# A change to a kernel

A Trainium2 kernel in Tile. Each change is traced through the code before it is run; then its result is given, and at the end why.

## The inputs

From the reference program:

~~~python
D_MODEL = 1024
BATCH = 1
SEQ = 256
DEPTH = 2
CHUNK = 64
Q_BLOCK = 128
N_A_LAYERS = (DEPTH + 1) // 2
N_B_LAYERS = DEPTH - N_A_LAYERS
A_HEADS = 16
A_HEAD_DIM = D_MODEL // A_HEADS
B_HEADS = 16
NOPE_DIM = 64
ROPE_DIM = 32
V_DIM = 64
Q_RANK = 768
KV_RANK = 256
ROPE_THETA = 10000.0
N_EXPERTS = 16
N_GROUPS = 4
EXPERTS_PER_GROUP = N_EXPERTS // N_GROUPS
GROUP_SCORE_TOP = 2
TOP_K = 2
D_EXPERT = 512
EPS = 1e-6
kernel_name = "fox_mla_yoco_grouped_moe_adaln"
_drawn_inputs = setup_inputs
def setup_inputs(seed: int = 0) -> dict:
    key = jax.random.key(seed)
    ks = iter(jax.random.split(key, 40))
    f32 = jnp.float32
    D = D_MODEL
    def w(shape, fan_in, gain=1.0):
        return gain * fan_in ** -0.5 * jax.random.normal(next(ks), shape, f32)
    def gain(shape):
        return 1.0 + 0.05 * jax.random.normal(next(ks), shape, f32)
    def small(shape, s):
        return s * jax.random.normal(next(ks), shape, f32)
    x = jax.random.normal(next(ks), (BATCH, SEQ, D), f32)
    c = jax.random.normal(next(ks), (BATCH, D), f32)
    offset = jax.random.randint(next(ks), (BATCH, 1), 0, 4096, dtype=jnp.int32)
    positions = (jnp.arange(SEQ, dtype=jnp.int32)[None, :] + offset).astype(jnp.int32)
    return {
        "x": x,
        "c": c,
        "positions": positions,
        "a_norm_g": gain((N_A_LAYERS, D)),
        "a_w_in": w((N_A_LAYERS, D, 3 * D + A_HEADS), D),
        "a_b_f": jax.random.uniform(next(ks), (N_A_LAYERS, A_HEADS), f32, 1.0, 5.0),
        "a_w_o": w((N_A_LAYERS, D, D), D),
        "kv_norm_g": gain((D,)),
        "kv_w_mod": w((D, 2 * D), D, 0.5),
        "kv_b_mod": small((2 * D,), 0.02),
        "kv_w_down": w((D, KV_RANK + ROPE_DIM), D),
        "kv_latent_g": gain((KV_RANK,)),
        "kv_w_up": w((KV_RANK, B_HEADS * (NOPE_DIM + V_DIM)), KV_RANK),
        "b_norm_g": gain((N_B_LAYERS, D)),
        "b_w_dq": w((N_B_LAYERS, D, Q_RANK), D),
        "b_q_norm_g": gain((N_B_LAYERS, Q_RANK)),
        "b_w_uq": w((N_B_LAYERS, Q_RANK, B_HEADS * (NOPE_DIM + ROPE_DIM)), Q_RANK),
        "b_w_o": w((N_B_LAYERS, B_HEADS * V_DIM, D), B_HEADS * V_DIM),
        "w_mod": w((DEPTH, D, 6 * D), D, 0.5),
        "b_mod": small((DEPTH, 6 * D), 0.02),
        "ffn_norm_g": gain((DEPTH, D)),
        "router_w": w((D, N_EXPERTS), D),
        "router_bias": small((N_EXPERTS,), 0.01),
        "exp_w_gate": w((DEPTH, N_EXPERTS, D, D_EXPERT), D),
        "exp_w_up": w((DEPTH, N_EXPERTS, D, D_EXPERT), D),
        "exp_w_down": w((DEPTH, N_EXPERTS, D_EXPERT, D), D_EXPERT),
        "final_norm_g": gain((D,)),
    }
def setup_inputs(seed=0):
    import zlib
    import numpy as np
    out = dict(_drawn_inputs(seed))
    spreads = {}
    factors = {'kv_norm_g': 4.281,
     'kv_b_mod': 5.277,
     'kv_latent_g': 4.096,
     'b_norm_g': 8.0,
     'b_q_norm_g': 8.0}
    for name, (base, spread) in spreads.items():
        noise = np.random.default_rng([zlib.crc32(name.encode()), seed]).standard_normal(out[name].shape)
        drawn = base * np.exp(spread * noise) if base else spread * noise
        out[name] = __import__('jax').numpy.asarray(drawn.astype(out[name].dtype))
    for name, factor in factors.items():
        out[name] = (out[name] * factor).astype(out[name].dtype)
    return out
~~~

## The kernel

This version passes the check below. Parts that the changes do not touch are left out, as marked.

~~~python
import math
from contextlib import ExitStack
import numpy as np
import concourse.bass as bass
import concourse.tile as tile
from concourse import mybir
from concourse._compat import with_exitstack
import concourse._compat as _compat
def _warn_once_fixed(msg, *args, **kwargs):
    kwargs.pop("level", None)
    pass
_compat.warn_once_per_call_stack = _warn_once_fixed
_compat.log.warn_once_per_call_stack = _warn_once_fixed
try:
    import concourse.bass as _b
# ... lines 16 to 25 left out
D = 1024
S = 256
T = S // 128
H = 16
HD = 64
ROPE = 32
QR = 768
KVR = 256
E = 16
EG = 4
F = 512
EPS = 1e-6
# ... lines 38 to 45 stand in the diff
for _k, _w in _PACK:
    _AT[_k] = (_n, _n + _w)
    _n += _w
NPACK = _n
@with_exitstack
def trunk_kernel(ctx, tc, A, out):
    nc = tc.nc
    V, SC, PL, PE = nc.vector, nc.scalar, nc.gpsimd, nc.tensor
    cst = ctx.enter_context(tc.tile_pool(name="cst", bufs=1))
    big = ctx.enter_context(tc.tile_pool(name="big", bufs=1))
    wk = ctx.enter_context(tc.tile_pool(name="wk", bufs=2))
    sm = ctx.enter_context(tc.tile_pool(name="sm", bufs=4))
    wp = ctx.enter_context(tc.tile_pool(name="wp", bufs=NB))
    psp = ctx.enter_context(tc.tile_pool(name="psp", bufs=1, space=bass.MemoryType.PSUM))
# ... lines 60 to 67 stand in the diff
    def moe_items(l):
        items = []
        for i in range(E // 2):
            for nm in ("g", "u"):
                w = A["exp_w_gate" if nm == "g" else "exp_w_up"]
                for c in range(2):
                    for e in range(2):
                        r = w[l, 2 * i + e].rearrange("(p k) n -> p k n", k=8)
                        items.append(((nm, l, i, c, e), r[:, 4 * c:4 * c + 4, :]))
            for c in range(2):
                for e in range(2):
# ... lines 79 to 84 stand in the diff
            plan(*it)
            while n < min(len(side), int((i + 1) * per + 1e-6)):
                plan(*side[n])
                n += 1
        for it in side[n:]:
            plan(*it)
    W0, W1, KVM = A["w_mod"][0], A["w_mod"][1], A["kv_w_mod"]
    for it in mod_unit("sc1_0", W0, D) + mod_unit("sh1_0", W0, 0):
        plan(*it)
# ... lines 94 to 110 stand in the diff
    r = A["b_w_dq"][0].rearrange("(p k) n -> p k n", k=8)
    u = A["kv_w_up"].rearrange("(p k) (a n) -> p k a n", k=2, a=2)
    q = A["b_w_uq"][0].rearrange("(p k) n -> p k n", k=6)
    for j in range(4):
        plan(("dq", j), r[:, 2 * j:2 * j + 2, :])
    def kvu(g):
        return ("kvu", g), u[:, :, :, 256 * g:256 * g + 256]
    plan(*kvu(0))
    for j in range(3):
        plan(("uqr", j), q[:, 2 * j:2 * j + 2, D:D + 512])
    main = []
    for g in range(4):
# ... lines 123 to 171 stand in the diff
            _, name, j = key
            w = get(key)
            if j == 0:
                macc[name] = big.tile([128, D], F32, name="macc", bufs=2)
            acc = macc[name]
            for kk in range(2):
                k = 2 * j + kk
                if k == 0:
# ... lines 180 to 188 stand in the diff
    nc.sync.dma_start(pack, A["pack"])
    def pk(name):
        return pack[:, _AT[name][0]:_AT[name][1]]
    x = cst.tile([128, T, D], F32, name="x")
# ... lines 193 to 202 stand in the diff
    lgcol, qgcol, bf, rbias = pk("lg"), pk("qg"), pk("bf"), pk("rb")
    iop = cst.tile([128, 128], I32, name="iop")
    nc.gpsimd.iota(iop, pattern=[[1, 128]], base=0, channel_multiplier=-1)
    ident = cst.tile([128, 128], F32, name="ident")
    V.tensor_scalar(ident, iop, 0.0, None, op0=ALU.is_equal)
    ones = cst.tile([128, 256], F32, name="ones")
    V.memset(ones, 1.0)
    strictb = cst.tile([128, 128], BF16, name="strictb")
    V.tensor_scalar(strictb, iop, 0.0, None, op0=ALU.is_gt)
    onesb = cst.tile([128, 128], BF16, name="onesb")
    V.memset(onesb, 1.0)
# ... lines 214 to 230 left out
    V.tensor_scalar(fMB, pmh, 80.0, None, op0=ALU.is_equal)
# ... lines 232 to 234 left out
    V.tensor_scalar(fB, fA, -1.0, 1.0, op0=ALU.mult, op1=ALU.add)
# ... lines 236 to 240 left out
    SC.activation(cact, pk("ccol"), AF.Silu)
# ... lines 242 to 245 left out
    for i, f in enumerate(INV_FREQ):
        nc.gpsimd.memset(invf[:, i:i + 1], float(f))
    def rotary():
# ... lines 249 to 253 left out
        for _ in range(2):
            V.tensor_scalar(rn, ang, 1.0 / (2 * math.pi), 12582912.0, op0=ALU.mult, op1=ALU.add)
            V.tensor_scalar(rn, rn, 12582912.0, None, op0=ALU.subtract)
            for cpart in TWO_PI:
                V.scalar_tensor_tensor(ang, rn, -cpart, ang, op0=ALU.mult, op1=ALU.add)
# ... lines 259 to 261 left out
        V.tensor_tensor(cosT, cosT, cosT, op=ALU.mult)
        V.tensor_scalar(cosT, cosT, -2.0, 1.0, op0=ALU.mult, op1=ALU.add)
    finish_at = {}
    M = {}
    def fin_col(name, b, bias, gain=None):
        acc = macc.pop(name)
        r_ = cst.tile([128, 8], F32, name="c_" + name)
        ps = bank(b)
        for k in range(8):
            PE.matmul(ps[:, k:k + 1], acc[:, k::8], ones[:, 0:1], start=True, stop=True)
        V.tensor_tensor(r_, ps[:, 0:8], bias, op=ALU.add)
# ... lines 273 to 284 stand in the diff
            PE.matmul(ps, ones[:, 0:128], acc[:, 512 * h:512 * h + 512], start=True, stop=True)
            SC.activation(g_[:, 512 * h:512 * h + 512], ps, AF.Copy)
        M[name] = g_
    def fin_router(l, G, sh, b):
        rwG = wk.tile([128, 8, E], F32, name="rwG", bufs=1)
        V.tensor_tensor(rwG, rw, M[G][:, :, None].to_broadcast([128, 8, E]), op=ALU.mult)
        ps = bank(b)
        for k in range(8):
            PE.matmul(ps[:, 0:E], M[sh][:, k:k + 1].to_broadcast([128, 128]), rw[:, k, :], start=k == 0, stop=k == 7)
        zc = wk.tile([128, E], F32, name="zc", bufs=1)
        V.tensor_copy(zc, ps[:, 0:E])
        M["router", l] = (rwG, zc)
    def split(src, lo_eng):
        dims = src.shape[1:]
        n_ = 1
        for d_ in dims:
            n_ *= d_
        hi = big.tile([128, 512], F32R, name="wh", bufs=4)
        lo = big.tile([128, 512], F32R, name="wl", bufs=4)
        def view(t_):
            v_ = t_[:, :n_]
# ... lines 306 to 311 left out
        SC.activation(hi, src, AF.Copy)
        lo_eng.tensor_tensor(lo, src, hi.bitcast(F32), op=ALU.subtract)
# ... lines 314 to 318 left out
    def rstd(xn, t):
        ss = sm.tile([128, 2], F32, name="ss")
        rs = sm.tile([128, 1], F32, name="rs")
        for h in range(2):
            cs = slice(512 * h, 512 * h + 512)
            SC.activation(xn[:, t, cs], x[:, t, cs], AF.Square, accum_out=ss[:, h:h + 1])
        V.tensor_tensor(rs, ss[:, 0:1], ss[:, 1:2], op=ALU.add)
        V.tensor_scalar(rs, rs, 1.0 / D, EPS, op0=ALU.mult, op1=ALU.add)
        PL.tensor_tensor(rs, rs, mhalf[:, 0:1], op=ALU.pow)
        return rs
    def normalise():
        xn = big.tile([128, T, D], F32, name="xn", tag="o8")
        rs = [rstd(xn, t) for t in range(T)]
        for t in range(T):
            V.tensor_scalar(xn[:, t, :], x[:, t, :], rs[t], None, op0=ALU.mult)
        return xn, rs
    def turn(src, stride, nk, outs, banks):
        for kk in range(0, nk, 2):
            ps = bank(banks[(kk // 2) % len(banks)])
            for k in (kk, kk + 1):
                for t in range(T):
                    o = (k - kk) * 256 + t * 128
                    PE.transpose(ps[:, o:o + 128], src[:, t, k::stride], ident)
            psv = ps.rearrange("p (a b) -> p a b", a=2)
            for dst, G, sh, pair in outs:
                d_ = dst[kk // 2]
                if G is None:
                    if kk % 4:
                        V.tensor_copy(d_, psv)
                    else:
                        SC.activation(d_, psv, AF.Copy)
                    continue
                hf = wk.tile([128, 2, S], F32, name="hf", tag="t2", bufs=3) if pair else d_
                for i, k in enumerate((kk, kk + 1)):
                    if i:
                        V.tensor_scalar(hf[:, i], psv[:, i], G[:, k:k + 1],
                                        None if sh is None else sh[:, k:k + 1], op0=ALU.mult,
                                        **({} if sh is None else {"op1": ALU.add}))
                    elif sh is None:
                        SC.activation(hf[:, i], psv[:, i], AF.Copy, scale=G[:, k:k + 1])
                    else:
                        SC.activation(hf[:, i], psv[:, i], AF.Identity, scale=G[:, k:k + 1], bias=sh[:, k:k + 1])
                if pair:
                    SC.activation(d_[:, 0], hf, AF.Copy)
                    (PL if kk % 4 else V).tensor_tensor(d_[:, 1], hf, d_[:, 0].bitcast(F32), op=ALU.subtract)
    def parts(name, nk=8):
        t_ = big.tile([128, 2, nk, S], F32R, name=name, tag="h16")
        return t_, [t_[:, :, kk:kk + 2, :] for kk in range(0, nk, 2)]
    SL = (slice(0, 128), slice(128, 384))
    def att_scores(hl, qa, ka, mask, scale, b):
# ... lines 369 to 375 stand in the diff
            V.tensor_tensor_reduce(y[:, SL[i]], ps[:, SL[i]], mask[:, 128 - 128 * i:256], scale=1.0, scalar=-3.0e38,
                                   op0=ALU.add, op1=ALU.max, accum_out=m[:, i:i + 1])
        V.tensor_scalar(m, m, -scale, None, op0=ALU.mult)
        for i in range(2):
            SC.activation(y[:, SL[i]], y[:, SL[i]], AF.Exp, scale=scale, bias=m[:, i:i + 1],
                          accum_out=s_[:, i:i + 1])
        V.reciprocal(s_, s_)
        for i in range(2):
            V.tensor_scalar(y[:, SL[i]], y[:, SL[i]], s_[:, i:i + 1], None, op0=ALU.mult)
        return y
    def att_turn(h, y, b):
# ... lines 387 to 393 stand in the diff
            SC.activation(pT, ps[:, 0:384], AF.Copy)
        return pT
    def att_pv(pTs, v, dst, b):
        ps = bank(b)
        for pr in range(2):
            for e in range(2):
                hl = 2 * pr + e
                d_ = ps[64 * e:64 * e + 64, 256 * pr:256 * pr + 256]
                PE.matmul(d_, v[:, 0, 64 * hl:64 * hl + 64], pTs[hl][:, 0:256], start=True, stop=False)
            for e in range(2):
                hl = 2 * pr + e
                d_ = ps[64 * e:64 * e + 64, 256 * pr + 128:256 * pr + 256]
                PE.matmul(d_, v[:, 1, 64 * hl:64 * hl + 64], pTs[hl][:, 256:384], start=False, stop=True)
        SC.activation(dst, ps.rearrange("p (a b) -> p a b", a=2), AF.Copy)
    def attention(mask, scale, proj, name, gname):
        oT = big.tile([128, 8, S], F32, name="oT", tag="o8")
# ... lines 410 to 413 left out
        def turns():
            for hl in range(4):
                pTs[hl] = att_turn(hl, ys.pop(hl), 4 + hl % 2)
        def pv(g, b):
            att_pv([pTs.pop(hl) for hl in range(4)], qkv[g][2], oT[:, 2 * g:2 * g + 2, :], b)
# ... lines 419 to 426 left out
        ohl = big.tile([128, 2, 8, S], F32R, name="ohl", tag="h16")
        def osplit(a, b, eng):
            SC.activation(ohl[:, 0, a:b, :], oT[:, a:b, :], AF.Copy)
            eng.tensor_tensor(ohl[:, 1, a:b, :], oT[:, a:b, :], ohl[:, 0, a:b, :].bitcast(F32), op=ALU.subtract)
        for g in range(3):
            osplit(2 * g, 2 * g + 2, PL if g == 1 else V)
        pieces = [(t, half) for t in range(T) for half in range(2)]
        accs = {p_: bank(b) for p_, b in zip(pieces, (0, 7, 1, 6))}
        ws = {}
        for hp in range(8):
            if hp == 6:
# ... lines 438 to 443 stand in the diff
                    for t in range(T):
                        mm3(accs[t, half], [ohl[:, j, hp, 128 * t:128 * t + 128] for j in range(2)], ws[hp, half],
                            hp == 0, False)
            if hp < 6 and hp % 2:
                done((name, hp // 2))
        for t, half in pieces:
            for hp in (6, 7):
                mm3(accs[t, half], [ohl[:, j, hp, 128 * t:128 * t + 128] for j in range(2)], ws[hp, half],
                    False, hp == 7)
# ... lines 453 to 459 stand in the diff
        V.tensor_scalar(dst[0:64, 0:4:2, :], src[0:64], scale, None, op0=ALU.mult)
        SC.activation(dst[0:64, 1:4:2, :], src[64:128], AF.Copy, scale=scale)
    R = slice(64, 96)
    def new_qkv(keys=True):
        qa = big.tile([128, 4, S], F32, name="qa", bufs=2)
        ka = big.tile([128, 4, S], F32, name="ka", bufs=2) if keys else None
        v = big.tile([128, T, 256], F32, name="v", bufs=2)
        return qa, ka, v
    ring = {"n": 0}
# ... lines 469 to 475 stand in the diff
            for c in range(2):
                ps = bank(2 + 2 * t + c)
                for kk in range(4):
                    PE.transpose(ps[:, 128 * kk:128 * kk + 128], x[:, t, 4 * c + kk::8], ident)
                xT = big.tile([128, 4, 128], F32, name="xT", tag="wh", bufs=4)
                if c:
                    V.tensor_copy(xT, ps.rearrange("p (k q) -> p k q", k=4))
                else:
                    SC.activation(xT, ps.rearrange("p (k q) -> p k q", k=4), AF.Copy)
# ... lines 485 to 490 stand in the diff
            V.scalar_tensor_tensor(zz[:, t, :], z[t][:, 0:E], rs[t], zc, op0=ALU.mult, op1=ALU.add)
        sc = wk.tile([128, T, E], F32, name="rsc", bufs=1)
        SC.activation(sc, zz, AF.Sigmoid)
        xst = big.tile([128, 2, T, D], F32R, name="xs", tag="h16")
        xs = {(j, t): xst[:, j, t, :] for j in range(2) for t in range(T)}
        for t in range(T):
            SC.activation(xs[0, t], xn[:, t, :], AF.Copy)
            for h, eng in enumerate((PL, V if t else PL)):
                cs_ = slice(512 * h, 512 * h + 512)
                eng.tensor_tensor(xs[1, t][:, cs_], xn[:, t, cs_], xs[0, t][:, cs_].bitcast(F32), op=ALU.subtract)
        TG = T * 4
        sel = wk.tile([128, TG, EG], F32, name="rsel", bufs=1)
        V.tensor_tensor(sel.rearrange("p (t g) e -> p t (g e)", t=T), sc,
                        rbias[:, None, :].to_broadcast([128, T, E]), op=ALU.add)
# ... lines 505 to 508 left out
        V.tensor_tensor(ce, other, mine, op=ALU.is_equal)
        V.tensor_tensor(cm, other, mine, op=ALU.is_gt)
        V.tensor_tensor(ce, ce, U[:, None, :, :].to_broadcast([128, TG, EG, EG]), op=ALU.mult)
        V.tensor_tensor(cm, cm, ce, op=ALU.add)
        rank = wk.tile([128, TG, EG], F32, name="rrank", bufs=1)
        V.tensor_reduce(rank, cm, axis=AX.X, op=ALU.add)
        duo = wk.tile([128, TG, EG], F32, name="rduo", bufs=1)
        V.scalar_tensor_tensor(duo, rank, 2.0, sel, op0=ALU.is_lt, op1=ALU.mult)
        gs = wk.tile([128, T, 4], F32, name="rgs", bufs=1)
        g8 = gs.rearrange("p t g -> p (t g)")
        V.tensor_reduce(g8, duo, axis=AX.X, op=ALU.add)
        gm = wk.tile([128, T], F32, name="rgm", bufs=1)
        V.tensor_reduce(gm, gs, axis=AX.X, op=ALU.max)
        V.tensor_tensor(gs, gs, gm[:, :, None].to_broadcast([128, T, 4]), op=ALU.is_equal)
        V.tensor_tensor(gs, gs, first[:, None, :].to_broadcast([128, T, 4]), op=ALU.mult)
        V.tensor_reduce(gm, gs, axis=AX.X, op=ALU.max)
# ... lines 525 to 534 left out
        V.scalar_tensor_tensor(pos, pp[:, 0:32].rearrange("p (t e) -> p t e", t=T), 1.0, mask,
                               op0=ALU.add, op1=ALU.mult)
        P = [big.tile([128, E, CAP], F32R, name="P", tag="ka", bufs=2) for t in range(T)]
# ... lines 538 to 543 left out
        V.tensor_tensor(comb, sc, mask, op=ALU.mult)
        wsum = wk.tile([128, T], F32, name="rwsum", bufs=1)
        V.tensor_reduce(wsum, comb, axis=AX.X, op=ALU.add)
# ... lines 547 to 553 left out
        V.tensor_reduce(cmax, cnt, axis=AX.X, op=ALU.max)
# ... lines 555 to 558 left out
        cs = wk.tile([128, E // 2], F32, name="rcs", bufs=1)
        yh = big.tile([128, 2, D], F32R, name="yh", tag="o8")
        XG, PT = {}, {}
        def pair(t, i):
            return P[t][:, 2 * i:2 * i + 2, :].rearrange("p e s -> p (e s)")
        def fold(i, ps, k0):
            for kk in range(4):
                k = k0 + kk
                src = ps[:, 128 * kk:128 * kk + 128]
                if kk % 2:
                    V.tensor_scalar(XG[i][:, k, :], src, G[:, k:k + 1], sh[:, k:k + 1],
                                    op0=ALU.mult, op1=ALU.add)
                else:
                    SC.activation(XG[i][:, k, :], src, AF.Identity, scale=G[:, k:k + 1], bias=sh[:, k:k + 1])
        def gather_rows(i):
            rows = big.tile([128, D], F32, name="rows", tag="qa", bufs=2)
            XG[i] = big.tile([128, 8, 128], F32, name="XG", tag="qa", bufs=2)
            for half in range(2):
                cs_ = slice(512 * half, 512 * half + 512)
                ps = bank(4 + half)
                for n in range(4):
                    PE.matmul(ps, pair(n // 2, i), xs[n % 2, n // 2][:, cs_], start=n == 0, stop=n == 3)
                if half:
                    V.tensor_copy(rows[:, cs_], ps)
                else:
                    SC.activation(rows[:, cs_], ps, AF.Copy)
            for half in range(2):
                ps = bank(2 + half)
                for kk in range(4):
                    PE.transpose(ps[:, 128 * kk:128 * kk + 128], rows[:, 4 * half + kk::8], ident)
                fold(i, ps, 4 * half)
        def gather(i, half, b):
            ps = bank(b)
            if half == 0:
                XG[i] = big.tile([128, 8, 128], F32, name="XG", tag="qa", bufs=2)
            for kk in range(4):
                k = 4 * half + kk
# ... lines 596 to 601 left out
            fold(i, ps, 4 * half)
        def slots(i, b):
# ... lines 604 to 609 left out
            PT[i] = wk.tile([128, T, 128], F32R, name="PT")
            V.tensor_copy(PT[i], ps[:, 0:256].rearrange("p (t q) -> p t q", t=T))
            for e in range(2):
                V.tensor_copy(cs[64 * e:64 * e + 64, i:i + 1], ps[64 * e:64 * e + 64, 256 + e:257 + e])
# ... lines 614 to 625 left out
        acc = {}
        def scatter(i, halves=(0, 1)):
            for half in halves:
                for t in range(T):
                    if i == 0:
                        acc[t, half] = bank(2 * t + half)
                    for j in range(2):
                        PE.matmul(acc[t, half], PT[i][:, t, :], yh[:, j, 512 * half:512 * half + 512],
                                  start=i == 0 and j == 0, stop=i == E // 2 - 1 and j == 1)
        gather_rows(0)
        regs = None
        for i in range(E // 2):
            pg = wide("g", i, 4)
            sg = wk.tile([128, F], F32, name="sg", tag="t2", bufs=3)
# ... lines 640 to 646 stand in the diff
            a = wk.tile([128, F], F32, name="act", tag="t2", bufs=3)
            V.scalar_tensor_tensor(a, sg, cs[:, i:i + 1], pu, op0=ALU.mult, op1=ALU.mult)
            if i:
                scatter(i - 1)
            pa = bank(4)
            for k in range(4):
                PE.transpose(pa[:, 128 * k:128 * k + 128], a[:, k::4], ident)
            aT = wk.tile([128, 4, 128], F32, name="aT", tag="t2", bufs=3)
            pav = pa.rearrange("p (a b) -> p a b", a=4)
            SC.activation(aT[:, 0:2], pav[:, 0:2], AF.Copy)
            V.tensor_copy(aT[:, 2:4], pav[:, 2:4])
            if i < E // 2 - 1:
                gather(i + 1, 0, 5)
            for half in range(2):
                py = bank(6 + half)
                cs_ = slice(512 * half, 512 * half + 512)
                for e in range(2):
                    get(("d", l, i, half, e))
                for k in range(4):
                    for e in range(2):
                        PE.matmul(py[64 * e:64 * e + 64, :], aT[:, k, 64 * e:64 * e + 64],
                                  live["d", l, i, half, e][:, k, :], start=k == 0, stop=k == 3)
                for e in range(2):
                    done(("d", l, i, half, e))
                if half == 0 and i < E // 2 - 1:
# ... lines 672 to 678 stand in the diff
            scatter(E // 2 - 1, (half,))
            cs_ = slice(512 * half, 512 * half + 512)
            for t in range(T):
                V.tensor_tensor(x[:, t, cs_], x[:, t, cs_], acc[t, half], op=ALU.add)
        vmax = nc.values_load(cmaxi[0:1, 0:1], min_val=0, max_val=S)
        with tc.If(vmax > CAP):
            rest = wk.tile([128, T, E], F32, name="rrest", bufs=1)
            V.tensor_scalar(rest, pos, float(CAP), None, op0=ALU.is_gt)
            V.tensor_tensor(rest, rest, comb, op=ALU.mult)
            xr = big.tile([128, T, D], F32, name="xr", tag="o8")
            for t in range(T):
                V.tensor_tensor(xr[:, t, :], xs[0, t].bitcast(F32), xs[1, t].bitcast(F32), op=ALU.add)
            hT = [big.tile([128, 2, S], F32, name="hT", tag="wl", bufs=4) for _ in range(4)]
            turn(xr, 8, 8, [(hT, G, sh, False)], (0, 1, 2, 3))
            for e in range(E):
                ve = nc.values_load(cnti[0:1, e:e + 1], min_val=0, max_val=S)
                with tc.If(ve > CAP):
                    for t in range(T):
                        ps2 = {}
                        for nm, b in (("g", 0), ("u", 1)):
                            ps2[nm] = bank(b)
                            w = A["exp_w_gate" if nm == "g" else "exp_w_up"][l, e].rearrange("(p k) n -> p k n", k=8)
                            for c in range(4):
                                wt = big.tile([128, 2, F], F32, name="wt", tag="qa", bufs=2)
# ... lines 703 to 707 left out
                        sg = wk.tile([128, F], F32, name="sg", tag="t2", bufs=3)
                        SC.activation(sg, ps2["g"], AF.Silu)
                        a = wk.tile([128, F], F32, name="act", tag="t2", bufs=3)
# ... lines 711 to 713 left out
                            PE.transpose(pa[:, 128 * k:128 * k + 128], a[:, k::4], ident)
                        aT = wk.tile([128, 4, 128], F32, name="aT", tag="t2", bufs=3)
                        V.tensor_copy(aT, pa.rearrange("p (a b) -> p a b", a=4))
                        py = [bank(3), bank(4)]
                        w = A["exp_w_down"][l, e].rearrange("(p k) n -> p k n", k=4)
                        for k in range(4):
                            wt = big.tile([128, D], F32, name="wt", tag="qa", bufs=2)
                            nc.sync.dma_start(wt, w[:, k, :])
                            for half in range(2):
                                PE.matmul(py[half], aT[:, k, :], wt[:, 512 * half:512 * half + 512],
                                          start=k == 0, stop=k == 3)
# ... lines 725 to 736 stand in the diff
    mods()
    fin_col("sc1_0", 6, bcol[0][:, 1, :], pk("ga"))
    fin_col("sh1_0", 6, bcol[0][:, 0, :])
    h2, h2p = parts("h2")
    turn(xn, 8, 8, [(h2p, M["sc1_0"], M["sh1_0"], True)], (0, 1, 2, 3))
    pf = bank(6)
    for c in range(2):
        wfs = split(get("wf")[:, 4 * c:4 * c + 4, :], V)
        for kk in range(4):
            k = 4 * c + kk
            mm3(pf[0:96, 0:256], [w_[:, kk, :] for w_ in wfs], [h2[:, j, k, :] for j in range(2)], k == 0, k == 7)
    done("wf")
    zf = wk.tile([128, S], F32, name="zf", bufs=1)
    ef = wk.tile([128, S], F32, name="ef", bufs=1)
    V.tensor_scalar(zf[R], pf[R, 0:256], bf[R], None, op0=ALU.add)
# ... lines 752 to 754 left out
    V.scalar_tensor_tensor(zf[R], zf[R], 0.0, ef[R], op0=ALU.min, op1=ALU.subtract)
    V.tensor_tensor_scan(ef[R], ones[R, 0:256], zf[R], 0.0, op0=ALU.mult, op1=ALU.add)
    def proj_a(g, part, qkv):
        if part == 0:
            qa, ka, v = new_qkv()
            V.tensor_scalar(qa[R, :, :], ef[R, None, :].to_broadcast([32, 4, S]), fA[R], fB[R],
                            op0=ALU.mult, op1=ALU.add)
            for hl in range(4):
                h = 4 * g + hl
                V.tensor_scalar(ka[R, hl, :], ef[R], fMA[R, h:h + 1], fMB[R, h:h + 1], op0=ALU.mult, op1=ALU.add)
            for j, dst, scl in ((0, qa, HD ** -0.5), (1, ka, 1.0)):
                ps = ring_bank()
                w = get(("in", g, j))
                for blk in range(2):
                    for c in range(2):
                        ws = split(w[:, 4 * c:4 * c + 4, 128 * blk:128 * blk + 128], PL)
# ... lines 771 to 777 left out
        ps = [ring_bank(), ring_bank()]
        w = get(("in", g, 2))
        for c in range(4):
            ws = split(w[:, 2 * c:2 * c + 2, :], PL)
            for kk in range(2):
                k = 2 * c + kk
                for t in range(T):
                    mm3(ps[t][:, 0:256], [h2[:, i, k, 128 * t:128 * t + 128] for i in range(2)],
                        [w_[:, kk, :] for w_ in ws], k == 0, k == 7)
        done(("in", g, 2))
# ... lines 788 to 798 stand in the diff
    hk = [big.tile([128, 2, 2, S], F32R, name="hk", tag=("qa", "ka")[i % 2], bufs=2) for i in range(4)]
    h2, h2p = parts("h2")
    turn(xn, 8, 8, [(hk, M["sc_kv"], M["sh_kv"], True), (h2p, M["sc1_1"], M["sh1_1"], True)], (0, 1, 2, 3))
    def rms_small(srcs, n, dst):
        sq = sm.tile([128, len(srcs)], F32, name="sq")
        o = 0
        for i, s_ in enumerate(srcs):
            w_ = s_.shape[-1]
            SC.activation(dst[:, o:o + w_], s_, AF.Square, accum_out=sq[:, i:i + 1])
            o += w_
        for i in range(1, len(srcs)):
            V.tensor_tensor(sq[:, 0:1], sq[:, 0:1], sq[:, i:i + 1], op=ALU.add)
        V.tensor_scalar(sq[:, 0:1], sq[:, 0:1], 1.0 / n, EPS, op0=ALU.mult, op1=ALU.add)
        nc.gpsimd.tensor_tensor(sq[:, 0:1], sq[:, 0:1], mhalf[:, 0:1], op=ALU.pow)
        o = 0
        for s_ in srcs:
            w_ = s_.shape[-1]
            V.tensor_scalar(dst[:, o:o + w_], s_, sq[:, 0:1], None, op0=ALU.mult)
            o += w_
    ckv = wk.tile([128, T, KVR], F32, name="ckv", tag="t2", bufs=3)
# ... lines 819 to 821 left out
    for k in range(8):
        ws = split(get(("kvd", k // 4))[:, k % 4, :], PL if k % 2 else V)
# ... lines 824 to 836 left out
    V.tensor_tensor(krr[:, :, 16:32], krr[:, :, 16:32], tr[:, :, 1], op=ALU.add)
# ... lines 838 to 844 left out
    cq = big.tile([128, T, QR], F32, name="cq", tag="o8")
    pq = [(bank(0), bank(1)), (bank(2), bank(3))]
    for k in range(8):
        for j, n in ((0, 512), (1, 256)):
            ws = split(get(("dq", k // 2))[:, k % 2, 512 * j:512 * j + n], V if j == 0 and k % 2 else PL)
# ... lines 850 to 855 left out
    def kv_part(g):
        qa, ka, v = new_qkv(g < 2)
        if g < 2:
            kas.append(ka)
# ... lines 860 to 865 left out
        wn, wv = split(w[:, :, 0, :], PL), split(w[:, :, 1, :], PL)
# ... lines 867 to 885 left out
    qr = [big.tile([128, 512], F32, name="qr", tag="yb", bufs=2) for t in range(T)]
    pr_ = [bank(0), bank(1)]
    for j in range(3):
        for kk in range(2):
            k = 2 * j + kk
            ws = split(get(("uqr", j))[:, kk, :], PL if kk else V)
# ... lines 892 to 894 left out
    for t in range(T):
        src = pr_[t].rearrange("p (h a r) -> p h a r", h=H, a=2)
        dst = qr[t].rearrange("p (h a r) -> p h a r", h=H, a=2)
        tmp = wk.tile([128, 512], F32, name="qt", tag="t2", bufs=3).rearrange("p (h a r) -> p h a r", h=H, a=2)
        cb = cosT[:, t, None, None, :].to_broadcast([128, H, 2, 16])
        sb_ = sinT[:, t, None, None, :].to_broadcast([128, H, 2, 16])
        V.tensor_tensor(dst, src, cb, op=ALU.mult)
        V.tensor_tensor(tmp, src, sb_, op=ALU.mult)
        V.tensor_tensor(dst[:, :, 0], dst[:, :, 0], tmp[:, :, 1], op=ALU.subtract)
        V.tensor_tensor(dst[:, :, 1], dst[:, :, 1], tmp[:, :, 0], op=ALU.add)
    def proj_b(g, part, qkv):
# ... lines 906 to 918 left out
        ps = ring_bank()
        w = get(("uq", g))
        for blk in range(2):
            for c in range(2):
                ws = split(w[:, 3 * c:3 * c + 3, 128 * blk:128 * blk + 128], PL)
                for kk in range(3):
                    k = 3 * c + kk
                    mm3(ps[:, 256 * blk:256 * blk + 256], [w_[:, kk, :] for w_ in ws],
                        [cqT[:, i, k, :] for i in range(2)], k == 0, k == 5)
        done(("uq", g))
# ... lines 929 to 943 stand in the diff
    parts, rest = [], 2.0 * math.pi
    for _ in range(3):
        e = math.floor(math.log2(rest))
        q = 2.0 ** (e - 7)
        p = math.floor(rest / q) * q
        parts.append(p)
        rest -= p
    parts.append(float(np.float32(rest)))
    return parts
TWO_PI = _two_pi_parts()
_INS = ["x", "positions", "a_w_in", "a_w_o", "kv_w_mod", "kv_w_down", "kv_w_up", "b_w_dq", "b_w_uq", "b_w_o",
        "w_mod", "b_mod", "exp_w_gate", "exp_w_up", "exp_w_down", "final_norm_g"]
def kernel(**inputs):
    import concourse.bacc as _bacc
    from concourse.bass_utils import run_bass_kernel_spmd as _run
    inputs = {k: np.asarray(v) for k, v in inputs.items()}
    nc = _bacc.Bacc("TRN2", target_bir_lowering=False, num_devices=1)
    arrays, args = {}, {}
    def add(name, a):
        a = np.ascontiguousarray(a)
        arrays[f"in_{name}_dram"] = a
        args[name] = nc.dram_tensor(f"in_{name}_dram", a.shape, mybir.dt.from_np(a.dtype), kind="ExternalInput").ap()
# ... lines 966 to 968 left out
    def cols(v):
        return v.reshape(-1, 128, v.shape[-1] // 128).transpose(1, 0, 2).reshape(128, -1)
    wf = inputs["a_w_in"][0][:, 3 * D:].reshape(128, 8, H)
    bf = inputs["a_b_f"][0].reshape(H, 1)
    z = np.zeros((128, 1), np.float32)
    small = {
        "ccol": cols(inputs["c"]),
        "bcol0": cols(inputs["b_mod"][0].reshape(6, D)),
        "bcol1": cols(inputs["b_mod"][1].reshape(6, D)),
        "kvb": cols(inputs["kv_b_mod"].reshape(2, D)),
# ... lines 979 to 981 left out
        "gb": cols(inputs["b_norm_g"]),
# ... lines 983 to 989 left out
    for name in _INS:
# ... lines 991 to 995 left out
        add(name, a)
    add("pack", np.concatenate([small[k] for k, _ in _PACK], axis=1))
    add("w_f", np.concatenate([np.zeros((128, 8, 64), np.float32), wf, wf], axis=2).reshape(128, 8 * 96))
    out = nc.dram_tensor("out_0_dram", (1, S, D), F32, kind="ExternalOutput").ap()
# ... lines 1000 to 1003 left out
~~~

## The check

Each version is built for the chip and then run in the instruction-level simulator with its race detector on. The run must end, and the outputs must be finite and agree with the reference within bounds. A version can fail by a data race, a semaphore race, a deadlock, NaN or inf, wrong values, a read of memory that it has not written, or a refusal by the build. The simulator fills memory that was never written with NaN and refuses most reads of bytes that still belong to an earlier tile. Tile gives a tile its slot at its first write; tiles of one tag take their slots in the order in which the code first writes them, while other ready work may be reordered; a deadlock over slots is found when the kernel is built.

## Change 1, to the kernel above

~~~diff
--- before.py
+++ after.py
@@ -38,8 +38,7 @@
 CAP = 64
 NEG = -1.0e30
 NB = 10
-NEARLY = 16
-NMID = 12
+SPAT = (10, 11, 12, 13)
 _PACK = [("ccol", 8), ("bcol0", 48), ("bcol1", 48), ("kvb", 16), ("ga", 8), ("gf0", 8), ("gf1", 8), ("gb", 8),
          ("gkv", 8), ("lg", 2), ("qg", 6), ("bf", 1), ("rb", 16), ("rw", 128)]
 _AT, _n = {}, 0
@@ -60,8 +59,8 @@
     def bank(i):
         return psp.tile([128, 512], F32, name=f"b{i}", tag=f"b{i}")
     stream = []
-    def plan(name, src):
-        stream.append((name, src))
+    def plan(name, src, tags=None):
+        stream.append((name, src, tags))
     def mod_unit(name, w, c0):
         r = w.rearrange("(p k) n -> p k n", k=8)
         return [(("mod", name, j), r[:, 2 * j:2 * j + 2, c0:c0 + D]) for j in range(4)]
@@ -79,6 +78,19 @@
                     r = A["exp_w_down"][l, 2 * i + e].rearrange("(p k) n -> p k n", k=4)
                     items.append((("d", l, i, c, e), r[:, :, 512 * c:512 * c + 512]))
         return items
+    class Pieces:
+        def __init__(self, tiles):
+            self.tiles = tiles
+        def __getitem__(self, at):
+            return self.tiles[at[1]][at[0], at[2]]
+    SPARE = (("at",) * 4, ("at", "at", "v", "v"), ("wl",) * 4, ("wh",) * 4)
+    def plan_moe(l, side):
+        items = moe_items(l)
+        for i, it in enumerate(items):
+            if i == 8:
+                for s_ in side:
+                    plan(*s_)
+            plan(*it, SPARE[SPAT.index(i)] if i in SPAT else None)
     def weave(main, side, per):
         n = 0
         for i, it in enumerate(main):
@@ -94,17 +106,16 @@
     plan("wf", A["w_f"].rearrange("p (k n) -> p k n", k=8))
     win = A["a_w_in"][0].rearrange("(p k) n -> p k n", k=8)
     main = [(("in", g, j), win[:, :, j * D + 256 * g:j * D + 256 * g + 256]) for g in range(4) for j in range(3)]
-    side = (mod_unit("g1_0", W0, 2 * D) + mod_unit("sc2_0", W0, 4 * D) + mod_unit("sh2_0", W0, 3 * D)
-            + mod_unit("g2_0", W0, 5 * D) )
+    side = (mod_unit("g1_0", W0, 2 * D) + mod_unit("sc2_0", W0, 4 * D) + mod_unit("sh2_0", W0, 3 * D))
     weave(main, side, len(side) / len(main))
     wo = A["a_w_o"][0].rearrange("(k p) n -> p k n", p=128)
     for j in range(4):
         plan(("wo0", j), wo[:, 2 * j:2 * j + 2, :])
     side = (mod_unit("sc_kv", KVM, D) + mod_unit("sh_kv", KVM, 0)
             + mod_unit("sc1_1", W1, D) + mod_unit("sh1_1", W1, 0))
-    for it in side[:NEARLY]:
+    for it in side:
         plan(*it)
-    weave(moe_items(0), side[NEARLY:], max(1, 16 - NEARLY) / 88)
+    plan_moe(0, mod_unit("g2_0", W0, 5 * D))
     r = A["kv_w_down"].rearrange("(p k) n -> p k n", k=8)
     for j in range(2):
         plan(("kvd", j), r[:, 4 * j:4 * j + 4, :])
@@ -123,49 +134,72 @@
         main.append((("uq", g), q[:, :, 256 * g:256 * g + 256]))
         if g < 3:
             main.append(kvu(g + 1))
-    side = (mod_unit("g1_1", W1, 2 * D) + mod_unit("sc2_1", W1, 4 * D) + mod_unit("sh2_1", W1, 3 * D)
-            + mod_unit("g2_1", W1, 5 * D))
+    side = (mod_unit("g1_1", W1, 2 * D) + mod_unit("sc2_1", W1, 4 * D) + mod_unit("sh2_1", W1, 3 * D))
     wo = A["b_w_o"][0].rearrange("(k p) n -> p k n", p=128)
-    weave(main, side[:NMID], NMID / len(main))
+    weave(main, side, len(side) / len(main))
     for j in range(4):
         plan(("wo1", j), wo[:, 2 * j:2 * j + 2, :])
-    for it in side[NMID:]:
-        plan(*it)
-    for it in moe_items(1):
-        plan(*it)
+    plan_moe(1, mod_unit("g2_1", W1, 5 * D))
     live = {}
-    state = {"issued": 0, "used": 0}
+    state = {"issued": 0, "used": 0, "held": 0}
     macc = {}
-    def issue(n):
-        while state["issued"] < min(n, len(stream)):
-            name, src = stream[state["issued"]]
-            shp = src.shape[1:]
-            n_ = 1
-            for d_ in shp:
-                n_ *= d_
-            t = wp.tile([128, 2048], F32, name="w", tag="w")
-            v = t[:, :n_]
-            if len(shp) == 2:
-                v = v.rearrange("p (a b) -> p a b", a=shp[0])
+    spare = []
+    def issue():
+        while state["issued"] < len(stream):
+            name, src, tags = stream[state["issued"]]
+            if tags is None:
+                if state["held"] == NB:
+                    return
+                state["held"] += 1
+                n_ = math.prod(src.shape[1:])
+                t = wp.tile([128, 2048], F32, name="w", tag="w")
+                v = t[:, :n_]
+                if len(src.shape) == 3:
+                    v = v.rearrange("p (a b) -> p a b", a=src.shape[1])
+                    nc.sync.dma_start(v, src)
+                else:
+                    v = v.rearrange("p (a b c) -> p a b c", a=src.shape[1], b=src.shape[2])
+                    for a_ in range(src.shape[1]):
+                        nc.sync.dma_start(v[:, a_], src[:, a_])
+                live[name] = v
             else:
-                v = v.rearrange("p (a b c) -> p a b c", a=shp[0], b=shp[1])
-            if len(shp) == 3:
-                for a_ in range(shp[0]):
-                    nc.sync.dma_start(v[:, a_], src[:, a_])
-            else:
-                nc.sync.dma_start(v, src)
-            live[name] = v
+                if not spare or spare[0] != tags:
+                    return
+                spare.pop(0)
+                pool = {"at": (wk, 6), "v": (big, 2), "wl": (big, 4), "wh": (big, 4)}
+                tiles = [pool[g][0].tile([128, 512], F32, name="w4", tag=g, bufs=pool[g][1]) for g in tags]
+                for i, t in enumerate(tiles):
+                    nc.sync.dma_start(t, src[:, i, :])
+                live[name] = Pieces(tiles)
             state["issued"] += 1
+    def give(i):
+        spare.append(SPARE[i])
+        issue()
     def get(name):
-        while name not in live:
-            issue(state["issued"] + 1)
+        assert name in live, name
         return live[name]
+    def drop():
+        name, _, tags = stream[state["used"]]
+        del live[name]
+        state["used"] += 1
+        if tags is None:
+            state["held"] -= 1
+        issue()
     def done(name):
         assert stream[state["used"]][0] == name, (stream[state["used"]][0], name)
-        del live[name]
-        state["used"] += 1
-        issue(state["used"] + NB)
+        drop()
         mods()
+    brows = {"g1_0": (0, 2), "g2_0": (0, 5), "g1_1": (1, 2), "g2_1": (1, 5)}
+    rows = {}
+    def add_row(name, acc, j):
+        l, i = brows[name]
+        if j in (1, 2):
+            cs = slice(512 * (j - 1), 512 * j)
+            V.tensor_tensor(acc[0:1, cs], acc[0:1, cs], rows.pop(name), op=ALU.add)
+        if j in (0, 1):
+            row = wk.tile([1, 512], F32, name="brow", bufs=1)
+            nc.gpsimd.dma_start(row, A["b_mod"][l, i * D + 512 * j:i * D + 512 * j + 512].rearrange("(o n) -> o n", o=1))
+            rows[name] = row
     def mods():
         while state["used"] < len(stream) and stream[state["used"]][0][0] == "mod":
             key = stream[state["used"]][0]
@@ -180,9 +214,9 @@
                     V.tensor_scalar(acc, w[:, kk, :], cact[:, 0:1], None, op0=ALU.mult)
                 else:
                     V.scalar_tensor_tensor(acc, w[:, kk, :], cact[:, k:k + 1], acc, op0=ALU.mult, op1=ALU.add)
-            del live[key]
-            state["used"] += 1
-            issue(state["used"] + NB)
+            if name in brows:
+                add_row(name, acc, j)
+            drop()
             if j == 3 and name in finish_at:
                 finish_at.pop(name)()
     pack = cst.tile([128, NPACK], F32, name="pack")
@@ -193,10 +227,9 @@
     xin = A["x"][0].rearrange("(t p) d -> p t d", p=128)
     posi = cst.tile([128, T], I32, name="posi")
     nc.sync.dma_start(posi, A["positions"][0].rearrange("(t p) -> p t", p=128))
-    issue(2)
     for t in range(T):
         nc.scalar.dma_start(x[:, t, :], xin[:, t, :])
-    issue(NB)
+    issue()
     bcol = [pk(f"bcol{l}").rearrange("p (j k) -> p j k", k=8) for l in range(2)]
     kvb = pk("kvb").rearrange("p (j k) -> p j k", k=8)
     rw = pk("rw").rearrange("p (k n) -> p k n", k=8)
@@ -273,12 +306,8 @@
         if gain is not None:
             V.scalar_tensor_tensor(r_, r_, 1.0, gain, op0=ALU.add, op1=ALU.mult)
         M[name] = r_
-    def fin_bc(name, b, brow, tag):
+    def fin_bc(name, b, tag):
         acc = macc.pop(name)
-        for h in range(2):
-            row = wk.tile([1, 512], F32, name="brow", tag="t2", bufs=3)
-            nc.gpsimd.dma_start(row, brow[512 * h:512 * h + 512].rearrange("(o n) -> o n", o=1))
-            V.tensor_tensor(acc[0:1, 512 * h:512 * h + 512], acc[0:1, 512 * h:512 * h + 512], row, op=ALU.add)
         g_ = big.tile([128, D], F32, name=tag)
         for h in range(2):
             ps = bank(b)
@@ -369,7 +398,7 @@
         ps = bank(b)
         PE.matmul(ps[:, 0:128], qa[0:96, hl, 0:128], ka[0:96, hl, 0:128], start=True, stop=True)
         PE.matmul(ps[:, 128:384], qa[0:96, hl, 128:256], ka[0:96, hl, 0:256], start=True, stop=True)
-        y = wk.tile([128, 384], F32, name="yatt", bufs=4)
+        y = wk.tile([128, 384], F32, name="yatt", tag="at", bufs=6)
         m = sm.tile([128, 2], F32, name="matt")
         s_ = sm.tile([128, 2], F32, name="satt")
         for i in range(2):
@@ -387,7 +416,7 @@
         ps = bank(b)
         for j in range(3):
             PE.transpose(ps[:, 128 * j:128 * j + 128], y[:, 128 * j:128 * j + 128], ident)
-        pT = wk.tile([128, 384], F32, name="pT", bufs=4)
+        pT = wk.tile([128, 384], F32, name="pT", tag="at", bufs=6)
         if h % 4 == 3:
             V.tensor_copy(pT, ps[:, 0:384])
         else:
@@ -438,6 +467,8 @@
                 turns()
                 pv(3, 2)
                 osplit(6, 8, V)
+                give(0)
+                give(1)
             for half in range(2):
                 ws[hp, half] = split(get((name, hp // 2))[:, hp % 2, 512 * half:512 * half + 512], V if hp < 1 else PL)
                 if hp < 6:
@@ -453,7 +484,8 @@
             cs = slice(512 * half, 512 * half + 512)
             tmp = wk.tile([128, 512], F32, name="otmp", tag="t2", bufs=3)
             V.tensor_tensor(tmp, accs[t, half], M[gname][:, cs], op=ALU.mult)
-            V.tensor_tensor(x[:, t, cs], x[:, t, cs], tmp, op=ALU.add)
+            (V if t else PL).tensor_tensor(x[:, t, cs], x[:, t, cs], tmp, op=ALU.add)
+        give(2)
         done((name, 3))
     def head_rows(ps, dst, scale):
         src = ps.rearrange("p (a b) -> p a b", a=2)
@@ -469,7 +501,11 @@
     def ring_bank():
         ring["n"] += 1
         return bank((0, 1, 7)[ring["n"] % 3])
-    def moe(l, G, sh, g2):
+    def final_gain():
+        M["fg"] = big.tile([128, D], F32, name="fg", tag="g1")
+        src = A["final_norm_g"]
+        nc.gpsimd.dma_start(M["fg"], bass.AP(tensor=src.tensor, offset=src.offset, ap=[[0, 128], [1, D]]))
+    def moe(l, G, sh):
         rwG, zc = M["router", l]
         z = [bank(6), bank(7)]
         for t in range(T):
@@ -485,6 +521,7 @@
                 for kk in range(4):
                     PE.matmul(z[t][:, 0:E], xT[:, kk, :], rwG[:, 4 * c + kk, :],
                               start=c == 0 and kk == 0, stop=c == 1 and kk == 3)
+        give(3)
         xn, rs = normalise()
         zz = wk.tile([128, T, E], F32, name="rzz", bufs=1)
         for t in range(T):
@@ -640,7 +677,9 @@
             SC.activation(sg, pg, AF.Silu)
             if i == 0:
                 slots(0, 6)
-                if l == 0:
+                if l:
+                    final_gain()
+                else:
                     with tc.issue_after(late):
                         rotary()
             pu = wide("u", i, 5)
@@ -672,7 +711,7 @@
                     gather(i + 1, 1, 4)
                     slots(i + 1, 5)
                 yb = big.tile([128, 512], F32, name="yb", bufs=2)
-                V.tensor_tensor(yb, py, g2[:, cs_], op=ALU.mult)
+                V.tensor_tensor(yb, py, M[f"g2_{l}"][:, cs_], op=ALU.mult)
                 SC.activation(yh[:, 0, cs_], yb, AF.Copy)
                 V.tensor_tensor(yh[:, 1, cs_], yb, yh[:, 0, cs_].bitcast(F32), op=ALU.subtract)
         for half in range(2):
@@ -725,12 +764,12 @@
                         for half in range(2):
                             cs_ = slice(512 * half, 512 * half + 512)
                             yb = big.tile([128, 512], F32, name="yb", bufs=2)
-                            V.tensor_tensor(yb, py[half], g2[:, cs_], op=ALU.mult)
+                            V.tensor_tensor(yb, py[half], M[f"g2_{l}"][:, cs_], op=ALU.mult)
                             V.tensor_tensor(x[:, t, cs_], x[:, t, cs_], yb, op=ALU.add)
-    finish_at["g1_0"] = lambda: fin_bc("g1_0", 6, A["b_mod"][0, 2 * D:3 * D], "g1")
+    finish_at["g1_0"] = lambda: fin_bc("g1_0", 6, "g1")
     finish_at["sc2_0"] = lambda: fin_col("sc2_0", 6, bcol[0][:, 4, :], pk("gf0"))
     finish_at["sh2_0"] = lambda: (fin_col("sh2_0", 6, bcol[0][:, 3, :]), fin_router(0, "sc2_0", "sh2_0", 6))
-    finish_at["g2_0"] = lambda: fin_bc("g2_0", 6, A["b_mod"][0, 5 * D:6 * D], "g2")
+    finish_at["g2_0"] = lambda: fin_bc("g2_0", 6, "g2")
     finish_at["sc_kv"] = lambda: fin_col("sc_kv", 5, kvb[:, 1, :], pk("gkv"))
     finish_at["sh_kv"] = lambda: fin_col("sh_kv", 5, kvb[:, 0, :])
     xn, _ = normalise()
@@ -788,11 +827,11 @@
         for t in range(T):
             SC.activation(qkv[2][:, t, :], ps[t][:, 0:256], AF.Copy)
     attention(maskA, 1.0, proj_a, "wo0", "g1_0")
-    moe(0, M["sc2_0"], M["sh2_0"], M["g2_0"])
-    finish_at["g1_1"] = lambda: fin_bc("g1_1", 6, A["b_mod"][1, 2 * D:3 * D], "g1")
+    moe(0, M["sc2_0"], M["sh2_0"])
+    finish_at["g1_1"] = lambda: fin_bc("g1_1", 6, "g1")
     finish_at["sc2_1"] = lambda: fin_col("sc2_1", 6, bcol[1][:, 4, :], pk("gf1"))
     finish_at["sh2_1"] = lambda: (fin_col("sh2_1", 6, bcol[1][:, 3, :]), fin_router(1, "sc2_1", "sh2_1", 6))
-    finish_at["g2_1"] = lambda: fin_bc("g2_1", 6, A["b_mod"][1, 5 * D:6 * D], "g2")
+    finish_at["g2_1"] = lambda: fin_bc("g2_1", 6, "g2")
     xn, _ = normalise()
     fin_col("sc1_1", 6, bcol[1][:, 1, :], pk("gb"))
     fin_col("sh1_1", 6, bcol[1][:, 0, :])
@@ -929,15 +968,12 @@
         head_rows(ps, qa, 1.0)
         return kvs[g]
     attention(maskB, (HD + ROPE) ** -0.5, proj_b, "wo1", "g1_1")
-    fg = big.tile([128, D], F32, name="fg", tag="g1")
-    src = A["final_norm_g"]
-    nc.gpsimd.dma_start(fg, bass.AP(tensor=src.tensor, offset=src.offset, ap=[[0, 128], [1, D]]))
-    moe(1, M["sc2_1"], M["sh2_1"], M["g2_1"])
+    moe(1, M["sc2_1"], M["sh2_1"])
     xn = big.tile([128, T, D], F32, name="xn", tag="o8")
     rs = [rstd(xn, t) for t in range(T)]
     ov = out[0].rearrange("(t p) d -> p t d", p=128)
     for t in range(T):
-        V.scalar_tensor_tensor(xn[:, t, :], x[:, t, :], rs[t], fg, op0=ALU.mult, op1=ALU.mult)
+        V.scalar_tensor_tensor(xn[:, t, :], x[:, t, :], rs[t], M["fg"], op0=ALU.mult, op1=ALU.mult)
         nc.sync.dma_start(ov[:, t, :], xn[:, t, :])
 INV_FREQ = [1.0 * 10000.0 ** (-i / 16.0) for i in range(16)]
 def _two_pi_parts():
~~~

### Trace

1. Hunks in order.
   - Constants: `NEARLY` and `NMID` go; `SPAT = (10, 11, 12, 13)` comes.
   - `plan` carries tags.
   - `Pieces`, `SPARE` and `plan_moe` are new: four expert weights go in tags at/v/wl/wh, and four mod items precede MoE item 8.
   - Stream: `g2_0` and `g2_1` leave their old places and go to `plan_moe`.
   - `issue` and `drop` count `held` against `NB`; `give` and `done` call them, and `get` now only asserts that the item is in `live`.
   - `add_row` with `brows` adds the bias rows in a new one-buffer tag `brow`.
   - The initial `issue()` is merged into one call.
   - `fin_bc` loses its row code.
   - `yatt` and `pT` share tag `at`, 6 buffers.
   - Attention gains `give(0)`, `give(1)`, `give(2)`, and one residual add moves to PL for t = 0.
   - `moe` reads `M[f"g2_{l}"]`, calls `give(3)`, and loads `fg` through `final_gain`.
   - The call sites follow.

2. Does the spare indexing match shapes? `moe_items` yields 12 items per pair: g four, u four, d four. Items 10 and 11 are `("d", l, 0, 1, e)` and items 12 and 13 are `("g", l, 1, 0, e)`. Both sources are [128, 4, 512], so `src[:, i, :]` is [128, 512], one tile each. `[:, k, :]` reaches `Pieces.__getitem__` as a tuple and gives `tiles[k][:, :]`. The down-projection read shown is legal. The body of `wide` is not printed.

3. Can `get` find an item not yet issued? After `done(("wo0", 3))` and its 16 mod items, the window holds MoE items 0 to 7 plus g2_0 pieces 0 and 1: ten held. Dropping the four g items of pair 0 issues g2_0 pieces 2 and 3, then items 8 and 9, and then 10 to 13, since `spare` already holds all four tuples in order. In layer 1, the window after `done(("wo1", 3))` is also items 0 to 7 plus two g2_1 pieces. No reached `get` runs ahead of the window, so the assert holds.

4. Do the spare slots free up? `SPARE` takes 4 + 2 = 6 `at`, 2 `v`, 4 `wl`, 4 `wh`, which equals the buffer counts. They are allocated inside `wide("g", 0, 4)`, after the attention's last `pT`, `v` and `split` tiles and after the four `xT` tiles. The readers of those tiles are all earlier work that does not need the new weights. The `at` bytes are 6 x 2048 = 12288 against 8 x 1536 = 12288 before; `v`, `wl` and `wh` keep 2048 per slot. `brow` adds 2 KiB; the total cannot be formed from the printed lines.

5. Can `yatt` and `pT` in six slots stall? Four y tiles and pT0, pT1 fill the six. pT2 needs y0 freed, and y0's readers are pT0's transposes, already possible. pT3 takes y1. Where the next group's scores stand relative to `pv` is among the left-out lines, so nothing more is claimed.

6. The moved mod items: which tile do they accumulate in? `macc[name] = big.tile([128, D], F32, name="macc", bufs=2)` allows two accumulators alive. Which are alive when g2_0 starts? The order of macc tiles around layer 0's MoE is sc_kv, sh_kv, sc1_1, sh1_1, g2_0. sc_kv and sh_kv have entries in `finish_at`, so they are popped and read when their fourth piece arrives. sc1_1 and sh1_1 have no such entry. They are read only by `fin_col("sc1_1", 6, bcol[1][:, 1, :], pk("gb"))` and `fin_col("sh1_1", 6, ...)`, which stand after `moe(0, ...)` and a `normalise()`.

7. Does another line finish sc1_1 sooner? The `finish_at` assignments before the first `mods()` are g1_0, sc2_0, sh2_0, g2_0, sc_kv and sh_kv. An earlier finish would also make `macc.pop(name)` in the later call fail. So both slots are occupied throughout layer 0's MoE. In the passing code g2_0 was in the `side` before "wo0", finished ahead of these two, and no macc tile was started inside moe(0).

8. Can the scheduler hoist sc1_1's reading to free a slot? The g2_0 accumulator's first write is `V.tensor_scalar(acc, w[:, kk, :], cact[:, 0:1], ...)`, for piece 0, reached in `mods()` after the u items of pair 0. It is the third macc tile after sh_kv and both slots are held, so it needs one of the two; sc1_1's `fin_col` stands first, so sc1_1's slot would come free first. That release needs the `fin_col` matmuls `PE.matmul(ps[:, k:k + 1], acc[:, k::8], ...)`, with `ps = bank(6)`. Tag b6 has one buffer and its tiles are first written in code order. Ahead of that tile stand `fin_bc("g2_0", 6, "g2")`, whose matmul reads the g2_0 accumulator, and `py = bank(6 + half)`, whose reader `V.tensor_tensor(yb, py, M[f"g2_{l}"][:, cs_], ...)` needs the gain.

   The cycle is: g2_0 accumulator waits for sc1_1's release, which waits for fin_col's b6 tile, which waits for fin_bc's b6 tile, which waits for the g2_0 accumulator. Reordering other ready work cannot break it, because both tag orders are fixed. The `tc.If(vmax > CAP)` between them also depends on nothing that would help.

9. Layer 1 for comparison: before moe(1) the accumulators g1_1, sc2_1 and sh2_1 all have `finish_at` entries, so g2_1 would find a slot. The fault is confined to layer 0.

10. Remaining places. `add_row`: at j = 0 the row for columns 0 to 511 is loaded; at j = 1 it is added to `acc[0:1, 0:512]` and the second row is loaded; at j = 2 that one is added to columns 512 to 1023. Both halves land once, before `fin_bc` at j = 3. `acc` has been written at k = 0 by then. With `brow` at one buffer, the second load waits for the first add, which is traced earlier. The PL residual add takes `x` and `tmp`, both SBUF, so the Trainium skill's PSUM page ban on GpSimd does not bite. `final_gain` allocates tag g1 after attention 1's last use of `M["g1_1"]`, and its write precedes the final read under the name `M["fg"]`.

11. Weighing: the spare weights, the bias rows and the PL add close. The moved g2_0 items need a third accumulator while two slots stay held until after the MoE that needs g2_0. This wait cycle is certain on every schedule and is met when the slots are assigned at build. The forecast is a deadlock.

Verdict before the run: it deadlocks (chance of passing: 4 in 100).

### Result

The version deadlocked.

~~~text
DeadlockException: Deadlock detected!
Tile brow_2211 (needed by I-2212, InstDMACopy from kernel.py::201) is waiting for a slot of tag 'brow' (without tag= or offset=, a tile's tag is its name) of pool 'wk' (bufs=1); all of that tag's slots are held by brow_2204.
Tile macc_2201 (needed by I-2202, InstTensorScalarPtr from kernel.py::214) is waiting for a slot of tag 'macc' (without tag= or offset=, a tile's tag is its name) of pool 'big' (bufs=2); all of that tag's slots are held by macc_1892, macc_1909.
Tile w_2340 (needed by I-2341, InstDMACopy from kernel.py::159) is waiting for a slot of tag 'w' (without tag= or offset=, a tile's tag is its name) of pool 'wp' (bufs=10); all of that tag's slots are held by w_1920, w_1924, w_2095, w_2097, w_2107, w_2109, w_2218, w_2222, w_2272, w_2274.
Tile b7_2462 (needed by I-2463, InstMatmult from kernel.py::706) is waiting for a slot of tag 'b7' (without tag= or offset=, a tile's tag is its name) of pool 'psp' (bufs=1); all of that tag's slots are held by b7_2310.
Tile PT_2454 (needed by I-2455, InstTensorCopy from kernel.py::648) is waiting for a slot of tag 'PT' (without tag= or offset=, a tile's tag is its name) of pool 'wk' (bufs=2); all of that tag's slots are held by PT_2150, PT_2302.
If the tiles on a line above must be live at the same time, raise bufs= for their tag or give some of them another tag.
  line 1036, in kernel: with tile.TileContext(nc, schedule_with_timeline_sim=True) as tc:
~~~

## Trying a fix

Step 8 found it, on steps 6 and 7: `macc_2201` is `g2_0`'s accumulator, and the holders `macc_1892` and `macc_1909` are `sc1_1` and `sh1_1`. A repair must finish both before the MoE; `finish_at` does so without a third 4 KiB buffer.

~~~diff
--- before.py
+++ after.py
@@ -773,4 +773,6 @@
     finish_at["sc_kv"] = lambda: fin_col("sc_kv", 5, kvb[:, 1, :], pk("gkv"))
     finish_at["sh_kv"] = lambda: fin_col("sh_kv", 5, kvb[:, 0, :])
+    finish_at["sc1_1"] = lambda: fin_col("sc1_1", 5, bcol[1][:, 1, :], pk("gb"))
+    finish_at["sh1_1"] = lambda: fin_col("sh1_1", 5, bcol[1][:, 0, :])
     xn, _ = normalise()
     mods()
@@ -834,6 +836,4 @@
     finish_at["g2_1"] = lambda: fin_bc("g2_1", 6, "g2")
     xn, _ = normalise()
-    fin_col("sc1_1", 6, bcol[1][:, 1, :], pk("gb"))
-    fin_col("sh1_1", 6, bcol[1][:, 0, :])
     hk = [big.tile([128, 2, 2, S], F32R, name="hk", tag=("qa", "ka")[i % 2], bufs=2) for i in range(4)]
     h2, h2p = parts("h2")
~~~

Both accumulators are now read in `mods()` after `done(("wo0", 3))`, through bank 5 as `sc_kv` and `sh_kv` already are, so `g2_0` finds a slot and `fin_bc` can run. The result tiles sit in `cst` under their own names, so the space total stays the same. No line of the message names tag `at`. The remaining risk is a fault later in the MoE or in layer 1 that this deadlock hid. Chance of passing: 84 in 100.

The patched version passed the check.

The run confirms that reading `sc1_1` and `sh1_1` from `mods()` is enough for the build and the values; the patched version was not run on a chip. The patch cures the fault. It moves two column reductions ahead of the MoE, from bank 6 to bank 5, and keeps every part of the change. No run tested a hunk alone. The text before the run says that a repair must finish both; by the code that is stricter than needed. One free slot lets `g2_0`'s accumulator in, so finishing either one before the MoE would break this cycle, and so would a third `macc` buffer if the space allows it. Neither was run.

## Why change 1 failed

The rule that decides the case is stated with the check: tiles of one tag are first written in code order, so the reader that would free a slot cannot be moved ahead when its own tile comes, in that tile's tag order, after a tile whose work needs that slot. Before the change, `g2_0` stood in the `side` woven in ahead of "wo0". It was finished before `sc1_1` and `sh1_1` began, so their late readers held up nothing in the MoE.

On a chip. The build stops while the instructions are being ordered, so no program exists and nothing reaches a chip.

The trace in hindsight. Steps 6 to 8 decided it, and they hold. The message confirms the two held `macc` slots. It does not print b6, so that link of step 8 rests on the code; the patched version passes once the two readers stand before the MoE. Step 3's order of drops and step 2's use of `Pieces` for the gate weights rest on the left-out body of `wide`; step 5 stops at left-out lines. Step 10 traced the `brow` wait as harmless on its own; the message shows it beside the `macc` wait, and it passes with `brow` left at one buffer.

To carry over. When work is moved later in a planned stream, count which accumulators of its tag are still unread at that point. If they hold every slot, check whether their readers must wait, through a tag's order or through data, for something that needs the moved work.
